# A change to a kernel

A Trainium2 kernel in raw Bass. Each change is traced through the code before it is run; then its result is given, and at the end why.

## The inputs

From the reference program:

~~~python
D_MODEL = 1024
BATCH = 1
SEQ = 256
DEPTH = 2
PLE_DIM = 256
D_MIX = D_MODEL
CONV_WIDTH = D_MIX // 4
CONV_GROUPS = 4
CONV_KERNEL = 31
SSD_WIDTH = D_MIX // 2
SSD_HEADDIM = 64
SSD_HEADS = SSD_WIDTH // SSD_HEADDIM
SSD_NGROUPS = 2
SSD_STATE = 128
SSD_CONV = 4
SSD_CHUNK = 128
MLA_HEADS = 4
MLA_NOPE_DIM = 64
MLA_ROPE_DIM = 32
MLA_V_DIM = D_MIX // 4 // MLA_HEADS
MLA_WIDTH = MLA_HEADS * MLA_V_DIM
MLA_Q_RANK = D_MODEL // 4
MLA_KV_RANK = D_MODEL // 8
ROPE_BASE = 10000.0
Q_BLOCK = 128
D_FF = 7 * D_MODEL // 2
N_EXPERTS = 8
TOP_K = 2
MOE_BLOCK = 128
N_DENSE = (DEPTH + 1) // 2
N_MOE = DEPTH // 2
CONV_IN = 2 * CONV_WIDTH
SSD_XBC = SSD_WIDTH + 2 * SSD_NGROUPS * SSD_STATE
IN_COLS = CONV_IN + SSD_WIDTH + SSD_XBC + SSD_HEADS + MLA_Q_RANK + MLA_KV_RANK + MLA_ROPE_DIM
RMS_EPS = 1e-6
LN_EPS = 1e-5
kernel_name = 'hybrid_conv_ssd_mla_moe_ple_trunk'
~~~

The reference program's inputs, by name, type and shape:

~~~text
x: float32 [1, 256, 1024]
p: float32 [2, 1, 256, 256]
positions: int32 [1, 256]
attn_norm_g: float32 [2, 1024]
w_in: float32 [2, 1024, 2472]
conv_dw_w: float32 [2, 31, 256]
conv_dw_b: float32 [2, 256]
conv_ln_g: float32 [2, 256]
conv_ln_b: float32 [2, 256]
ssd_conv_w: float32 [2, 4, 1024]
ssd_conv_b: float32 [2, 1024]
ssd_dt_bias: float32 [2, 8]
ssd_a_log: float32 [2, 8]
ssd_d: float32 [2, 8]
ssd_norm_g: float32 [2, 512]
mla_q_norm_g: float32 [2, 256]
mla_w_uq: float32 [2, 256, 384]
mla_kv_norm_g: float32 [2, 128]
mla_w_ukv: float32 [2, 128, 512]
w_out: float32 [2, 1024, 1024]
ffn_norm_g: float32 [2, 1024]
dense_w_gate: float32 [1, 1024, 3584]
dense_w_up: float32 [1, 1024, 3584]
dense_w_down: float32 [1, 3584, 1024]
moe_router: float32 [1, 1024, 8]
moe_w_gate: float32 [1, 8, 1024, 3584]
moe_w_up: float32 [1, 8, 1024, 3584]
moe_w_down: float32 [1, 8, 3584, 1024]
ple_norm_g: float32 [2, 1024]
ple_w_gate: float32 [2, 1024, 1024]
ple_w_proj: float32 [2, 256, 1024]
final_norm_g: float32 [1024]
~~~

## The kernel

This version passes the check below. Parts that the changes do not touch are left out, as marked.

~~~python
from contextlib import ExitStack
import numpy as np
import concourse.bass as bass
from concourse import mybir
F32 = mybir.dt.float32
F32R = mybir.dt.float32r
I32 = mybir.dt.int32
U32 = mybir.dt.uint32
ALU = mybir.AluOpType
ACT = mybir.ActivationFunctionType
AX = mybir.AxisListType
P = 128
D = 1024
KT = D // P
SEQ = 256
NT = SEQ // P
DEPTH = 2
# ... lines 18 to 25 left out
SCONV = 4
# ... lines 27 to 33 left out
QD = NOPE + ROPE
# ... lines 35 to 62 left out
HALF = CHUNK // 2
RUN = HALF // P
# ... lines 65 to 87 left out
    at, out = 0, {}
# ... lines 89 to 96 left out
CONST_AT, CONST_N = layout(CONST_PARTS)
LAYER_AT, LAYER_N = layout(LAYER_PARTS)
def trunk(nc, params, x, p, positions, w_in, w_uq, w_ukv, w_out, dense_g, dense_u, dense_d, router,
          moe_g, moe_u, moe_d, ple_g, ple_p, final_g, out):
    with ExitStack() as ctx:
        def sb(name, n, dt=F32):
            return ctx.enter_context(nc.sbuf_tensor(name, [P, n], dt))
        def sem(name):
            return ctx.enter_context(nc.semaphore(name))
        def shared(name, n, over, n_over):
            at = -(-nc.sbuf_base // 32) * 32
            buf = sb(name, n)
# ... lines 109 to 112 left out
        xs_b = sb("xs", NT * D)
# ... lines 114 to 116 left out
        par = sb("par", CONST_N + DEPTH * LAYER_N)
# ... lines 118 to 128 left out
        psum = ctx.enter_context(nc.psum_tensor("psum", [P, 8, 512], F32))
        h = h_b[:, :].rearrange("p (t d) -> p t d", t=NT)
        xs = xs_b[:, :].rearrange("p (t d) -> p t d", t=NT)
# ... lines 132 to 135 left out
        def lp(L, name, i=0, n=1):
            a = CONST_N + L * LAYER_N + LAYER_AT[name] + i
            return par[:, a:a + n]
        ident, tri, ones, group, iota = (const(n) for n in ("ident", "tri", "ones", "group", "iota"))
# ... lines 140 to 194 left out
        xg_hi = arena_b_r[:, 0:KT * P].rearrange("p (k s) -> p k s", k=KT)
        xg_lo = arena_b_r[:, KT * P:2 * KT * P].rearrange("p (k s) -> p k s", k=KT)
# ... lines 197 to 199 left out
        sg = gates_f[:, 0:D].rearrange("p (t c) -> p t c", t=2)
        hs = hs_f.rearrange("p (t c) -> p t c", t=2)
# ... lines 202 to 229 left out
        gfin = arena_a[:, 4 * SEQ:4 * SEQ + D]
# ... lines 231 to 243 left out
        rms = vt(2)
        rstd = vt(2)
# ... lines 246 to 271 left out
        loaded = [sem(f"loaded{s}") for s in range(SLOTS)]
        mloaded = [sem(f"mloaded{s}") for s in range(M_SLOTS)]
        ple_in = [sem(f"ple_in{c}") for c in range(4)]
        hi_ready, lo_ready, unit_used = sem("hi_ready"), sem("lo_ready"), sem("unit_used")
        x_hi_ready, y_hi_ready, conv_hi_ready, h_hi_ready, p_hi_ready = (sem(n) for n in (
            "x_hi_ready", "y_hi_ready", "conv_hi_ready", "h_hi_ready", "p_hi_ready"))
        moe_x_hi, heavy_h_hi = sem("moe_x_hi"), sem("heavy_h_hi")
        params_in, pos_in, wsmall_in = (sem(n) for n in ("params_in", "pos_in", "wsmall_in"))
# ... lines 280 to 285 stand in the diff
        h_ready, sumsq, ms_ready, rms_ready, xs_ready = (sem(n) for n in (
            "h_ready", "sumsq", "ms_ready", "rms_ready", "xs_ready"))
        conv_ready, csq_ready, chn_ready = (sem(n) for n in (
            "conv_ready", "csq_ready", "chn_ready"))
        (xtap_ready, xbc_ready, pads_ready) = (sem(n) for n in ("xtap_ready", "xbc_ready", "pads_ready"))
        (dtn_ready, dte_ready, dtu_ready, dtl_ready, nega_ready, adt_ready, acsd_ready, ea_ready,
         dec_ready, mix_ready, xdd_ready, ygz_ready, gss_ready, grm_ready, ytok_ready) = (
             sem(n) for n in ("dtn_ready", "dte_ready", "dtu_ready", "dtl_ready", "nega_ready", "adt_ready",
                              "acsd_ready", "ea_ready", "dec_ready", "mix_ready", "xdd_ready",
                              "ygz_ready", "gss_ready", "grm_ready", "ytok_ready"))
        (lss_ready, lrm_ready, qk_ready, score_ready, prob_ready, yT_ready) = (
            sem(n) for n in ("lss_ready", "lrm_ready", "qk_ready", "score_ready",
                             "prob_ready", "yT_ready"))
        (chosen_ready, dv_ready, ev_ready, flag_ready, sel_ready, selg_ready) = (sem(n) for n in (
            "chosen_ready", "dv_ready", "ev_ready", "flag_ready", "sel_ready", "selg_ready"))
        trig_arg, trig_ready = sem("trig_arg"), sem("trig_ready")
        dve_step, rstd_ready = sem("dve_step"), sem("rstd_ready")
        exact_ready = sem("exact_ready")
        class Banks:
            def __init__(self):
                self.full = [sem(f"full{b}") for b in range(8)]
                self.free = [sem(f"free{b}") for b in range(8)]
                self.count = [0] * 8
                self.uses = {}
            def fill(self, pe, name, b):
                if self.count[b]:
                    pe.wait_ge(self.free[b], self.count[b])
# ... lines 313 to 326 left out
        banks = Banks()
        g_full, g_free, u_full, u_free = (sem(n) for n in ("g_full", "g_free", "u_full", "u_free"))
        selgT_full, selgT_ready = sem("selgT_full"), sem("selgT_ready")
        lg_full, lg_free, lu_full, lu_free, lT_full, lT_ready = (sem(n) for n in (
            "lg_full", "lg_free", "lu_full", "lu_free", "lT_full", "lT_ready"))
        light_used, ld_full, lxg_full, lx_ready = (sem(n) for n in ("light_used", "ld_full", "lxg_full", "lx_ready"))
        yh_ready, yl_ready, lyh_ready, lyl_ready = (sem(n) for n in ("yh_ready", "yl_ready", "lyh_ready", "lyl_ready"))
        hT_full, hT_free, d_full, ysb_ready, sc_full, sc_free, xg_full, xg_free = (sem(n) for n in (
# ... lines 335 to 343 left out
        def after(k, s, n=1):
# ... lines 345 to 348 left out
        def body_of(i):
            return (START, 0) if isinstance(i, int) and i == 0 else (BODY, -LATER)
        def light_at(i, s):
            return (i, s - LATER) if s >= LATER else (i - 1, s - LATER + M_UNITS)
        def is_start(i, c):
            return isinstance(i, int) and i == 0 and c < LATER
        def ch_done(i, ch):
            return i * NCH + ch + 1
        def half_done(i, ch, half):
            return (i * NCH + ch) * 2 + half + 1
        def lT_done(i, n):
            return i * len(LIGHT_FILLS) + n + 1
        def hT_done(i, n):
            return i * HT_FILLS + n + 1
        def sc_done(i, n):
# ... lines 364 to 369 stand in the diff
        def d_done(i, half):
            return i * 2 + half + 1
        def turn_of(i, c):
# ... lines 373 to 448 left out
        def _(pe):
            mm, tr = nc.tensor.matmul, nc.tensor.transpose
# ... lines 451 to 467 left out
            def product(o, a, b, first, final):
                mm(o, a[0], b[0], start=first, stop=False)
                mm(o, a[0], b[1], start=False, stop=False)
                return mm(o, a[1], b[0], start=False, stop=final)
            def at(parts, *index):
                return tuple(x[index] for x in parts)
            ALLP = slice(None)
            xTp, pTp = (xT_hi, xT_lo), (pT_hi, pT_lo)
            def transpose_x(key, added=None, bank0=0, bs=range(4)):
                for b in bs:
                    o = banks.fill(pe, (key, b), bank0 + b)
                    for q in range(2):
                        for t in range(NT):
# ... lines 481 to 484 left out
                            if added:
                                last = tr(o[:, c:c + P], h[:, t, kt * P:kt * P + P], ident)
                            else:
                                last = mm(o[:, c:c + P], h[:, t, kt * P:kt * P + P], diag[:, t, :],
# ... lines 489 to 494 stand in the diff
                    pe.wait_ge(*xT_banks.pop(kt // 2))
            def channels_by_tokens(key, b):
                exact = EXACT[len(last_reader)]
                w = unit()
                o = banks.fill(pe, key, b)
                for m in range(2):
                    for kt in range(KT):
                        if exact:
                            if m == 0 and kt == 0:
                                pe.wait_ge(exact_ready, 2 * key[1] + 2)
                            last = mm(o[:, m * SEQ:m * SEQ + SEQ], w[:, kt, m * P:m * P + P], xT[kt],
                                      start=kt == 0, stop=kt == KT - 1)
                        else:
                            wait_xT(kt)
                            last = product(o[:, m * SEQ:m * SEQ + SEQ], at(w, ALLP, kt, slice(m * P, m * P + P)),
                                           at(xTp, ALLP, kt), kt == 0, kt == KT - 1)
# ... lines 511 to 539 left out
            def mixers(L):
# ... lines 541 to 567 left out
                for t in range(NT):
                    o = banks.fill(pe, ("kv", L, t), 4 + t)
                    mm(o, ckvT[:, t * P:t * P + P], wkv_b, start=True, stop=True).then_inc(
# ... lines 571 to 587 left out
                mm(o[:, 2 * SH:3 * SH], ones, adt[:, 0:SH], start=True, stop=True).then_inc(
# ... lines 589 to 672 left out
                mm(o, group, cacc.rearrange("p m s -> p (m s)"), start=True, stop=True).then_inc(
# ... lines 674 to 677 left out
                for t in range(NT):
                    for hd in range(MH):
                        c0 = (t * MH + hd) * VD
                        for b in range(t + 1):
                            last = mm(o[:, c0:c0 + VD], prT[t][:, hd, b, :], vs[:, b, hd, :], start=b == 0, stop=b == t)
                last.then_inc(banks.is_full(("pv", L)), 1)
                def gain_rows(half, b):
                    o = banks.fill(pe, ("gain", half), b)
                    for q in range(4):
                        last = mm(o[:, q * P:q * P + P], lp(L, "g_ffn", 4 * half + q).to_broadcast([P, P]), ident,
                                  start=True, stop=True)
                    last.then_inc(banks.is_full(("gain", half)), 1)
                if L == DEPTH - 1:
                    gain_rows(0, 3)
                def y_transposed(j, b):
                    key = ("yT", L, j)
                    o = banks.fill(pe, key, b)
                    for q in range(2):
                        m = 2 * j + q
# ... lines 697 to 702 stand in the diff
                o = banks.fill(pe, ("var", L), 5)
                mm(o, group, csq.rearrange("p m s -> p (m s)"), start=True, stop=True).then_inc(
                    banks.is_full(("var", L)), 1)
                if L == DEPTH - 1:
# ... lines 707 to 710 left out
                if L == DEPTH - 1:
# ... lines 712 to 714 left out
                for i, pair in enumerate(OUT_ORDER):
# ... lines 716 to 718 left out
                    elif i < 3:
# ... lines 720 to 796 left out
            for L in range(DEPTH):
                pe.wait_ge(xs_ready, 2 * (L + 1))
                transpose_x(("n", 3 * L))
                mixers(L)
# ... lines 801 to 806 stand in the diff
                    transpose_half(1, 1)
                    pe.wait_ge(*banks.taken(("pT", 1)))
                    pw = unit()
                    embedding(1, pw, 0, 0, 7)
                wait_xT(kt)
                for t in range(NT):
                    last = mm(lg[t][:, 0:NE], xr[kt][:, t * P:t * P + P], rt_v[:, kt, :], start=kt == 0, stop=kt == KT - 1)
# ... lines 814 to 819 left out
            mm(o[:, 0:3 * NE], tri_r[:, 0:P], counted[:, 0:3 * NE], start=True, stop=False)
            mm(o[:, 0:3 * NE], every, counted[:, 5 * NE:], start=False, stop=False)
            mm(o[:, 0:3 * NE], every, counted[:, 2 * NE:5 * NE], start=False, stop=True).then_inc(
# ... lines 823 to 826 left out
            for b in (6, 7):
                pe.wait_ge(banks.free[b], banks.count[b])
# ... lines 829 to 843 left out
            def scatter_heavy(n, b):
                t, half = divmod(n, 2)
                cols = slice(half * 512, half * 512 + 512)
                mm(psum[:, b, :], spread_of[0][:, t, :], heavy_y_hi[:, cols], start=True, stop=False)
                mm(psum[:, b, :], spread_of[0][:, t, :], heavy_y_lo[:, cols], start=False, stop=True).then_inc(sc_full, 1)
# ... lines 849 to 854 left out
            def spread(i, b=7):
# ... lines 856 to 860 left out
                for t in range(2 * NT):
                    last = tr(psum[:, b, t * P:t * P + P], selg[:, t, :], ident)
                last.then_inc(selgT_full, 1)
            def heavy_in(i, c):
# ... lines 865 to 867 left out
                    pe.wait_ge(lo_ready, turn_of(i, c) + 1)
                w = heavy_high(c), moe_low(ring_heavy(c, is_start(i, c)))
                if u == 0 and ch == 0 and kt % 2 == 0 and (kt % 4 == 0 or not is_start(i, c)):
# ... lines 871 to 880 stand in the diff
                            pe.wait_ge(ysb_ready, d_done(i - 1, b))
# ... lines 882 to 888 stand in the diff
                c = DOWN0 + j
                group, part = divmod(j, PARTS)
                pe.wait_ge(lo_ready, turn_of(i, c) + 1)
                w = heavy_high(c), moe_low(ring_heavy(c))
                for r, half, c0, n, a in pieces_of(part):
                    kt = RUN * group + r
                    ch, t = divmod(kt, 2 * RUN)
                    if j == 0 and c0 == 0 and r == 0:
                        pe.wait_ge(u_free, half_done(i, NCH - 1, half))
                    pe.wait_ge(hT_free, hT_done(i, HEAVY_FILLS.index((ch, t // 4 * 4, min(4, 2 * RUN - t // 4 * 4)))))
                    last = product(psum[:, half, c0:c0 + n], at((ehT_hi, ehT_lo), ALLP, kt), at(w, ALLP, slice(a, a + n)),
# ... lines 900 to 904 left out
            def light_in(i, c):
# ... lines 906 to 908 left out
                if c == 0:
                    pe.wait_ge(lx_ready, i + 1)
                if kt == 0 and u:
# ... lines 912 to 917 stand in the diff
                        a = half * HALF + b * 512
                        last = mm(psum[half * LIGHT:half * LIGHT + LIGHT, 4 + b, 0:n], xl[:, kt, :], w[:, a:a + n],
                                  start=kt == 0, stop=kt == KT - 1)
                last.then_inc((lg_full, lu_full)[u] if kt == KT - 1 else light_used, 1)
            def light_down(i, j, tail=False):
# ... lines 923 to 928 left out
                for r, half, c0, n, a in pieces_of(part):
                    kt = RUN * group + r
                    last = mm(psum[half * LIGHT:half * LIGHT + LIGHT, 2 if tail else 6, c0:c0 + n], elT(kt), w[:, a:a + n],
                              start=kt == 0, stop=kt == FKT - 1)
# ... lines 933 to 939 stand in the diff
                elif r:
                    pe.wait_ge(hT_free, hT_done(i, r - 1))
                for q in range(n):
                    c = (t0 + q) * P
                    last = tr(psum[:, 7, q * P:q * P + P], sg_f[:, c:c + P], ident)
                last.then_inc(hT_full, 1)
            def light_hidden(i, f, b=6):
                ch, r, n = LIGHT_FILLS[f]
                pe.wait_ge(lu_free, ch_done(i, ch))
                for q in range(n):
                    last = tr(psum[:, b, q * P:q * P + P], light_s[:, (r + q) * P:(r + q + 1) * P], ident)
                last.then_inc(lT_full, 1)
            def beside(i, last=False):
                behind = not (isinstance(i, int) and i == 0)
                for k, s in body_of(i)[0]:
# ... lines 955 to 1000 left out
                    elif s == 41 and not last:
                        pe.wait_ge(sel_ready, i + 3)
                        pe.wait_ge(u_free, half_done(i, NCH - 1, 1))
# ... lines 1004 to 1031 left out
            for b in range(8):
                pe.wait_ge(banks.free[b], banks.count[b])
# ... lines 1034 to 1048 left out
            def last_x(half):
                transpose_x(("n", 3 * DEPTH - 1), lambda t, half: (sc_free, sc_done(n_iter - 1, 4 + 2 * half + t)), 4,
                            (2 * half, 2 * half + 1))
            pe.wait_ge(lyh_ready, n_iter)
            pe.wait_ge(sc_free, sc_done(n_iter - 1, 3))
            for t in range(NT):
                scatter_light(t, light_y_hi, LAST_SCATTER[2 * t:2 * t + 2], False)
            pe.wait_ge(lyl_ready, n_iter)
# ... lines 1057 to 1062 stand in the diff
                    w = after_unit(2 * half + i, HALF_K)
                    for t in range(NT):
                        o = banks.fill(pe, keys[t], bs[t]) if i == 0 else psum[:, bs[t], :]
                        for q in range(HALF_K):
                            kt = HALF_K * i + q
                            wait_xT(kt)
                            last = product(o, at(xTp, ALLP, kt, slice(t * P, t * P + P)), at(w, ALLP, q),
# ... lines 1070 to 1072 left out
                        elif half == 0 and t == 0:
# ... lines 1074 to 1110 left out
        def _(sp):
            def load(g, src, k, n):
                sp.dma_start(raw(g, k * n).rearrange("p (k n) -> p k n", k=k), src).then_inc(loaded[g % SLOTS], 16)
            for t in range(NT):
                sp.dma_start(h[:, t, :], x[0, t * P:t * P + P, :]).then_inc(x_in[t], 16)
            sp.dma_start(par[:, :], params).then_inc(params_in, 16)
            for g, u in enumerate(before_moe):
                if g >= SLOTS:
                    sp.wait_ge(*last_reader[g - SLOTS])
                load(g, *u)
            def moe_load(m, src):
                sp.dma_start(moe_raw(m).rearrange("p (k n) -> p k n", k=1), src).then_inc(mloaded[m % M_SLOTS], 16)
            sp.wait_ge(flag_ready, 1)
# ... lines 1124 to 1127 left out
            def beside(i, heavy, light_before, light):
                order_of, base = body_of(i)
                for n, (k, s) in enumerate(order_of):
                    if n < M_SLOTS and isinstance(i, int) and i == 0:
                        for s_old in range(n * CHUNK // UNIT, (n * CHUNK + CHUNK - 1) // UNIT + 1):
                            sp.wait_ge(*last_reader[N0 - 1 - (N0 - 1 - s_old) % SLOTS])
                    else:
                        sp.wait_ge(*reader_at(i, n - M_SLOTS))
# ... lines 1136 to 1142 left out
            sp.wait_ge(flag_ready, 2)
            before_last = sp.value_load(order[0:1, 0:1], min_val=PAIRS - 2, max_val=2 * PAIRS - 2)
            last_pair, n_iter = before_last + 1, before_last + 2
            with sp.Fori(PAIRS - 3, before_last) as before:
# ... lines 1147 to 1149 left out
            for j in range(M_DOWNS):
                sp.wait_ge(*tail_back(n_iter, j, M_SLOTS))
                moe_load(j - M_DOWNS, expert_unit(*last, DOWN0 + j))
            for c, (src, k, n) in enumerate(after_moe):
                covered = ((c + 1) * UNIT - 1) // CHUNK
                sp.wait_ge(*light_reader(n_iter - 1, M_UNITS - M_SLOTS + covered))
                sp.dma_start(after_raw(c).rearrange("p (k n) -> p k n", k=k), src).then_inc(ple_in[c], 16)
# ... lines 1157 to 1166 stand in the diff
        def _(pool):
            pool.dma_start(pos_i[:, :], positions).then_inc(pos_in, 16)
            for L in range(DEPTH):
# ... lines 1170 to 1181 left out
            pool.wait_ge(ygz_ready, DEPTH)
# ... lines 1183 to 1188 left out
            pool.wait_ge(*banks.taken((("n", 3 * DEPTH - 1), 0)))
            pool.dma_start(gfin, final_g.rearrange("(a n) -> a n", a=1).to_broadcast([P, D])).then_inc(gfin_in, 16)
        @block.scalar
        def _(act):
            A = nc.scalar.activation
            def split(g):
# ... lines 1195 to 1197 left out
                A(high(g, sizes[g]), raw(g, sizes[g]), ACT.Copy).then_inc(hi_ready, 1)
            def moe_split(i, c, m):
                act.wait_ge(*moe_landed(m, i))
                act.wait_ge(*high_reader(i, c))
                A(heavy_high(c), moe_raw(m), ACT.Copy).then_inc(hi_ready, 1)
# ... lines 1203 to 1208 left out
            def square(k, i, quarters):
                t, half, there = quarters[i]
                act.wait_ge(*there)
                if i == 3:
                    act.wait_ge(sumsq, 4 * k + 1)
                A((router_squares if k == 3 * DEPTH - 2 else squares)[i % 3], h[:, t, half * 512:half * 512 + 512], ACT.Square,
                  accum_out=ss[:, 2 * t + half:2 * t + half + 1]).then_inc(sumsq, 1)
            def norm(k, quarters, squared=0):
                if k:
                    warm_up()
                for i in range(squared, 4):
                    square(k, i, quarters)
                roots(k, quarters)
            def roots(k, quarters):
# ... lines 1223 to 1226 left out
                for t in range(NT):
                    half = [b for a, b, _ in quarters if a == t][1]
                    A(rms[:, t:t + 1], ss[:, 2 * t + half:2 * t + half + 1], ACT.Sqrt, scale=1.0 / D,
                      bias=ms[:, t:t + 1]).then_inc(rms_ready, 1)
# ... lines 1231 to 1237 left out
            def take_pT(L):
                o = banks.filled(act, ("pT", L))
                A(pT_hi[L], o.rearrange("p (k s) -> p k s", k=2), ACT.Copy).then_inc(p_hi_ready, 1)
            def park(half, t):
                o = banks.filled(act, ("pp", 1, half, t))
                a = (2 * half + t) * 512
                A(parking[:, a:a + 512], o, ACT.Copy).then_inc(banks.is_free(("pp", 1, half, t)), 1)
            def mixers(L):
# ... lines 1246 to 1263 left out
                A(lrm[:, 2:4], lss[:, 2:4], ACT.Sqrt, scale=1.0 / KVRANK, bias=eps_rms).then_inc(lrm_ready, 1)
                def take_xbc(j):
                    o = banks.filled(act, ("xbc", L, j))
                    for q in range(2):
                        m = 2 * j + q
                        A(xbcT[:, m, :], o[:, q * SEQ:q * SEQ + SEQ], ACT.Copy,
                          scale=lp(L, "sw", m * SCONV + SCONV - 1))
                    A(xpad[:, 2 * j:2 * j + 2, SCONV - 1:], o.rearrange("p (m s) -> p m s", m=2), ACT.Copy).then_inc(
# ... lines 1272 to 1282 left out
                A(ckvT, o[:, 0:SEQ], ACT.Copy, scale=lp(L, "kvg")).then_inc(banks.is_free(("ckvT", L)), 1)
# ... lines 1284 to 1292 left out
                for t in range(NT):
                    o = banks.filled(act, ("q", L, t))
                    A(qf[:, t, :, :], o[:, 0:MH * QD].rearrange("p (h d) -> p h d", h=MH), ACT.Copy).then_inc(
                        banks.is_free(("q", L, t)), 1)
                for t in range(NT):
                    o = banks.filled(act, ("kv", L, t)).rearrange("p (h d) -> p h d", h=MH)
                    A(kf[:, t, :, 0:NOPE], o[:, :, 0:NOPE], ACT.Copy)
                    A(vs[:, t, :, :], o[:, :, NOPE:], ACT.Copy).then_inc(banks.is_free(("kv", L, t)), 1)
# ... lines 1301 to 1305 left out
                for name, buf in (("qT", qT), ("kT", kT)):
                    for t in range(NT):
                        o = banks.filled(act, (name, L, t))
                        A(buf[0:QD, :, t * P:t * P + P], o[0:QD, :].rearrange("p (h s) -> p h s", h=MH),
                          ACT.Copy).then_inc(banks.is_free((name, L, t)), 1)
                o = banks.filled(act, ("btok", L))
                A(btok.rearrange("p g n -> p (g n)"), o[:, 0:SG * SN], ACT.Copy).then_inc(
# ... lines 1313 to 1331 left out
                for j in range(3):
                    o = banks.filled(act, ("prT", L, j))
                    A(prT_f[:, j * 512:(j + 1) * 512], o, ACT.Copy).then_inc(banks.is_free(("prT", L, j)), 1)
                o = banks.filled(act, ("st", L))
                A(st, o, ACT.Copy).then_inc(banks.is_free(("st", L)), 1)
# ... lines 1337 to 1344 left out
                A(grm, gss, ACT.Sqrt, scale=SG / SSDW, bias=eps_rms).then_inc(grm_ready, 1)
# ... lines 1346 to 1348 left out
                def take_yT(j):
                    o = banks.filled(act, ("yT", L, j))
                    for q in range(2):
                        m = 2 * j + q
                        last = A(yT_hi[:, m, :], o[:, q * SEQ:q * SEQ + SEQ], ACT.Copy,
                                 scale=lp(L, "sng", m) if j < 2 else 1.0)
# ... lines 1355 to 1363 left out
                for m in range(2):
                    last = A(csq[:, m, :], cacc[:, m, :], ACT.Silu, scale=lp(L, "lng", m), bias=lp(L, "lnb", m))
                last.then_inc(conv_hi_ready, 1)
                act.wait_ge(conv_hi_ready, 2 * L + 1)
                A(yT_hi[:, 6:8, :], csq, ACT.Copy).then_inc(conv_hi_ready, 1)
                if L == DEPTH - 1:
                    for half in range(2):
                        o = banks.filled(act, ("gain", half))
                        A(gain_of[half], o, ACT.Copy).then_inc(banks.is_free(("gain", half)), 1)
# ... lines 1373 to 1377 left out
            for L in range(DEPTH):
                f = NF + L * FRONT1
                if L == 0:
                    norm(0, [(t, half, (x_in[t], 16)) for t, half in quarters])
# ... lines 1382 to 1388 stand in the diff
                    split(L * FRONT1 + g)
                mixers(L)
                warm_up()
                o_added = [(t, half, banks.taken(("o", L, t, half))) for half in range(2) for t in range(NT)]
                for half in range(2):
                    for i in range(2):
                        square(3 * L + 1, 2 * half + i, o_added)
                    if L == 0:
                        take_xT(3 * L + 1, L, "g_ffn", (2 * half, 2 * half + 1))
                    else:
                        o = banks.filled(act, (("n", 3 * L + 1), 2 * half))
                        for q in range(2):
                            last = A(xr[4 * half + q], o[:, q * SEQ:q * SEQ + SEQ], ACT.Copy, scale=lp(L, "g_ffn", 4 * half + q))
# ... lines 1402 to 1407 left out
                if L == 0:
                    act.wait_ge(rstd_ready, 1)
                    h_done = [(t, half, banks.taken(("d", t, half))) for t, half in quarters]
                    for c in range(EXPERT_UNITS):
                        cb = c // 4
                        if c < 4 * NCB and c % 4 == 1:
                            for t in range(NT):
# ... lines 1415 to 1417 left out
                                A(dsg[:, t, :], o, ACT.Silu, scale=rstd[:, t:t + 1]).then_inc(banks.is_free(("g", cb, t)), 1)
                        if c < EXPERT_UNITS - 1:
                            split(f + c + LEAD)
                        if (4 < c < 4 * NCB and c % 4 == 1) or c == 4 * NCB:
                            for t in range(NT):
                                o = banks.filled(act, ("hT", cb - 1, t))
                                A(hT_hi[:, 4 * cb - 4:4 * cb, t * P:t * P + P],
                                  o.rearrange("p (k s) -> p k s", k=4), ACT.Copy).then_inc(h_hi_ready, 1)
                else:
# ... lines 1427 to 1437 left out
                    def first_heavy(half):
                        act.wait_ge(xg_full, half + 1)
                        A(xg_hi[:, 4 * half:4 * half + 4, :],
                          psum[:, (6, 7)[half], :].rearrange("p (k s) -> p k s", k=4), ACT.Copy).then_inc(moe_x_hi, 1)
                    def first_light():
                        act.wait_ge(lxg_full, 1)
                        A(xl_f, psum[:, 5, :], ACT.Copy).then_inc(lx_ready, 1)
                    def take_rows(i, part):
# ... lines 1446 to 1448 left out
                        A(xl_next.rearrange("p (k s) -> p k s", k=KT)[:, kts, :], o[:, :, P:], ACT.Copy).then_inc(
                            moe_x_hi, 1)
                    def next_light(i):
                        act.wait_ge(moe_x_hi, xg_done(i, 3))
                        act.wait_ge(lu_full, ch_done(i - 1, NCH - 1))
                        A(xl_f, xl_next, ACT.Copy).then_inc(lx_ready, 1)
# ... lines 1455 to 1458 left out
                    def silu(i, ch):
                        act.wait_ge(g_full, ch_done(i, ch))
                        if ch:
                            act.wait_ge(u_free, half_done(i, ch - 1, 1))
                        flat = psum[:, 0:4, :].rearrange("p b c -> p (b c)")
                        for half in range(2):
                            cols = slice(half * HALF, half * HALF + HALF)
                            A(in_runs(sg_f[:, cols]), by_run(flat[:, cols]), ACT.Silu).then_inc(g_free, 1)
# ... lines 1467 to 1472 left out
                    def light_hi(i, f, b=6):
# ... lines 1474 to 1476 left out
                        A(elT_f[:, a:a + n * P], psum[:, b, 0:n * P], ACT.Copy).then_inc(lT_ready, 1)
                    def take_spread(i, b=7):
                        act.wait_ge(selgT_full, i + 1)
                        A(spread_r, psum[:, b, :], ACT.Copy).then_inc(selgT_ready, 1)
                    def heavy_hi(i, r):
# ... lines 1482 to 1484 left out
                        A(ehT_hi[:, kt:kt + n, :], psum[:, 7, 0:n * P].rearrange("p (k s) -> p k s", k=n),
                          ACT.Copy).then_inc(heavy_h_hi, 1)
                    def take_heavy_y(i):
                        for half in range(2):
                            act.wait_ge(d_full, d_done(i, half))
                            A(heavy_y[:, half * 512:half * 512 + 512], psum[:, half, :], ACT.Copy).then_inc(
                                ysb_ready, 1)
                    def heavy_y_parts(i):
                        act.wait_ge(ysb_ready, d_done(i, 1))
                        A(heavy_y_hi, heavy_y, ACT.Copy).then_inc(yh_ready, 1)
                    def take_light_y(i, b=6):
                        act.wait_ge(ld_full, i + 1)
                        A(light_y_hi, psum[:, b, :], ACT.Copy).then_inc(lyh_ready, 1)
# ... lines 1498 to 1500 left out
                    A(heavy_high(0)[:, 0:D], moe_raw(0)[:, 0:D], ACT.Copy).then_inc(first_hi, 1)
                    A(heavy_high(0)[:, D:], moe_raw(0)[:, D:], ACT.Copy).then_inc(hi_ready, 1)
# ... lines 1503 to 1552 left out
                    def after_split(n, c):
                        act.wait_ge(ple_in[c], 16)
                        act.wait_ge(*high_reader(n, c))
                        A(high(N0 + c), after_raw(c), ACT.Copy).then_inc(hi_ready, 1)
# ... lines 1557 to 1572 left out
                for i in range(4):
                    square(3 * L + 2, i, h_done)
                roots(3 * L + 2, h_done)
                act.wait_ge(rstd_ready, 2 * L + 2)
                h_added = [(t, half, (h_ready, 4 * L + 2 * half + t + 1)) for half in range(2) for t in range(NT)]
                def first_half_squares():
                    for i in range(2):
# ... lines 1580 to 1587 stand in the diff
                f = NF + EXPERT_UNITS
                if L == 0:
                    split(f + 3)
# ... lines 1591 to 1595 left out
                else:
                    after_split(n_iter, 3)
                    gates(0)
# ... lines 1599 to 1604 stand in the diff
            steps = [0]
            def step(ins):
                steps[0] += 1
                ins.then_inc(dve_step, 1)
                dve.wait_ge(dve_step, steps[0])
            def means_of(k, by_half=False):
                for t in range(NT):
                    i = t if by_half else 2 * t
                    dve.wait_ge(sumsq, 4 * k + i + 1)
                    V.tensor_scalar(ms[:, t:t + 1], ss[:, 2 * t:2 * t + 1], 1.0 / D, RMS_EPS, ALU.mult,
                                    ALU.add).then_inc(ms_ready, 1)
            def rstd_of(k):
                dve.wait_ge(rms_ready, NT * (k + 1))
                if k % 3:
                    V.reciprocal(rstd, rms).then_inc(rstd_ready, 1)
                    dve.wait_ge(rstd_ready, k - k // 3)
                else:
                    step(V.reciprocal(rstd, rms))
            def diagonals():
                for t in range(NT):
                    V.tensor_scalar(diag[:, t, :], ident, rstd[:, t:t + 1], None, ALU.mult).then_inc(xs_ready, 1)
# ... lines 1626 to 1688 left out
            def mixers(L):
# ... lines 1690 to 1800 left out
                scale = float(QD) ** -0.5
# ... lines 1802 to 1908 left out
            def embed(L, n_iter):
# ... lines 1910 to 1915 left out
                for half in range(2):
                    buf = sg if half == 0 else hs
                    for t in range(NT):
                        dve.wait_ge(*banks.taken(("pg", L, half, t)))
                        if L:
                            a = (2 * half + t) * 512
                            step(V.tensor_tensor(buf[:, t, :], fetched[:, a:a + 512], buf[:, t, :], ALU.mult))
                        else:
                            o = banks.filled(dve, ("pp", L, half, t))
# ... lines 1925 to 1932 stand in the diff
                dve.wait_ge(p_hi_ready, L + 1)
                o = banks.filled(dve, ("pT", L))
                rest(pT_lo[L], o.rearrange("p (k s) -> p k s", k=2), pT_hi[L]).then_inc(banks.is_free(("pT", L)), 1)
            def experts():
# ... lines 1937 to 1942 left out
                blocks = [slice(t * 8, t * 8 + 8) for t in range(NT)]
# ... lines 1944 to 1946 left out
                for t, c in enumerate(blocks):
# ... lines 1948 to 2026 left out
                def light_y_rest(i, b=6):
                    dve.wait_ge(lyh_ready, i + 1)
                    rest(light_y_lo, psum[:, b, :], light_y_hi).then_inc(lyl_ready, 1)
                def first_heavy(half):
                    dve.wait_ge(moe_x_hi, half + 1)
                    kts = slice(4 * half, 4 * half + 4)
                    rest(xg_lo[:, kts, :], psum[:, (6, 7)[half], :].rearrange("p (k s) -> p k s", k=4),
                         xg_hi[:, kts, :]).then_inc(xg_free, 1)
                def take_rows(i, part):
                    dve.wait_ge(moe_x_hi, xg_done(i, part))
                    kts = slice(2 * part, 2 * part + 2)
                    rest(xg_lo[:, kts, :], rows_of(XG_BANKS[part])[:, :, 0:P], xg_hi[:, kts, :]).then_inc(xg_free, 1)
                def by_run(v):
                    return v.rearrange("p (c r) -> p r c", r=RUN)
                def in_runs(v):
# ... lines 2042 to 2048 stand in the diff
                        v = in_runs(sg_f[:, cols])
                        V.tensor_tensor(v, by_run(flat[:, cols]), v, ALU.mult).then_inc(u_free, 1)
                def light_gated(i, ch):
# ... lines 2052 to 2054 left out
                    V.tensor_tensor(v, by_run(psum[:, 4:6, :].rearrange("p b c -> p (b c)")[:, 0:HALF]), v,
                                    ALU.mult).then_inc(lu_free, 1)
                def heavy_rest(i, r):
                    dve.wait_ge(heavy_h_hi, hT_done(i, r))
                    ch, t, n = HEAVY_FILLS[r]
                    kt = ch * 2 * RUN + t
                    rest(ehT_lo[:, kt:kt + n, :], psum[:, 7, 0:n * P].rearrange("p (k s) -> p k s", k=n),
# ... lines 2062 to 2166 left out
            for L in range(DEPTH):
# ... lines 2168 to 2218 left out
                        after_split(n_iter, 1 + half)
                means_of(3 * L + 2, by_half=L > 0)
                rstd_of(3 * L + 2)
# ... lines 2222 to 2233 stand in the diff
    mask = np.zeros((P, 2 * P))
    mask[:, P:] = np.where(i[:, None] >= i[None, :], 0.0, NEG)
    inv = np.float32(10000.0) ** (-np.arange(0, ROPE, 2, dtype=np.float32) / np.float32(ROPE))
# ... lines 2237 to 2249 left out
    for L in range(DEPTH):
# ... lines 2251 to 2272 left out
~~~

## The check

Each version is built for the chip and then run in the instruction-level simulator with its race detector on. The run must end, and the outputs must be finite and agree with the reference within bounds. A version can fail by a data race, a semaphore race, a deadlock, NaN or inf, wrong values, a read of memory that it has not written, or a refusal by the build. The simulator fills memory that was never written with NaN and refuses most reads of bytes that still belong to an earlier tile.

## Change 1, to the kernel above

~~~diff
--- before.py
+++ after.py
@@ -280,6 +280,7 @@
         x_in = [sem(f"x_in{t}") for t in range(NT)]
         ptok_in, last_ptok_in, gfin_in, out_ready, out_done = (sem(n) for n in (
             "ptok_in", "last_ptok_in", "gfin_in", "out_ready", "out_done"))
+        out_scaled, last_rstd, gained = sem("out_scaled"), sem("last_rstd"), sem("gained")
         table_in, eps_ready = sem("table_in"), sem("eps_ready")
         parked_out, fetched_in = sem("parked_out"), sem("fetched_in")
         first_hi, first_lo = sem("first_hi"), sem("first_lo")
@@ -364,6 +365,8 @@
             return i * 8 + n + 1
         def xg_done(i, part):
             return part // 2 + 1 if isinstance(i, int) and i == 0 else i * 4 + part - 1
+        def up_bank(i, ch):
+            return 4 if isinstance(i, int) and i == 0 and ch == 0 else 0
         XG_BANKS = (2, 3, 7, 6)
         def rows_of(b):
             return psum[:, b, 0:2 * ROWS].rearrange("p (k s) -> p k s", k=2)
@@ -489,6 +492,10 @@
                                           start=True, stop=True)
                     last.then_inc(banks.is_full((key, b)), 1)
                     xT_banks[b] = banks.taken((key, b))
+            def keep_running(n, b):
+                pe.wait_ge(banks.free[b], banks.count[b])
+                for _ in range(n):
+                    mm(psum[:, b, :], ident, par[:, 0:512], start=True, stop=True)
             xT_banks = {}
             def wait_xT(kt):
                 if kt // 2 in xT_banks:
@@ -697,6 +704,8 @@
                         for t in range(NT):
                             last = tr(o[:, q * SEQ + t * P:q * SEQ + t * P + P], ytok[:, t, m * P:m * P + P], ident)
                     last.then_inc(banks.is_full(key), 1)
+                if L == 0:
+                    keep_running(1, 3)
                 pe.wait_ge(*banks.taken(("pv", L)))
                 y_transposed(2, 0)
                 pe.wait_ge(csq_ready, L + 1)
@@ -801,6 +810,7 @@
                 if L == 0:
                     dense()
                     ple(0)
+                    keep_running(4, 4)
             lg = [banks.fill(pe, ("lg", t), t) for t in range(NT)]
             for kt in range(KT):
                 if kt == HALF_K:
@@ -871,10 +881,16 @@
                     pe.wait_ge(xg_free, xg_done(i, kt // 2))
                 if c == 0 and not in_halves:
                     pe.wait_ge(xg_free, xg_done(i, 1))
+                b0 = up_bank(i, ch) if u else 0
+                if b0 and kt == 0:
+                    pe.wait_ge(lx_ready, 1)
                 for b in range(4):
                     if kt == 0 and b < 2:
                         if u:
-                            pe.wait_ge(g_free, half_done(i, ch, b))
+                            if not b0:
+                                pe.wait_ge(g_free, half_done(i, ch, b))
+                        elif ch and up_bank(i, ch - 1):
+                            pe.wait_ge(g_free, half_done(i, ch - 1, b))
                         elif ch:
                             pe.wait_ge(u_free, half_done(i, ch - 1, b))
                         elif not in_halves:
@@ -882,7 +898,7 @@
                     if in_halves and b % 2 == 0:
                         pe.wait_ge(*((first_lo, 1), (lo_ready, S0 + 1))[b // 2])
                     cols = slice(b * 512, min(b * 512 + 512, CHUNK))
-                    last = product(psum[:, b, 0:cols.stop - cols.start], at((xg_hi, xg_lo), ALLP, kt), at(w, ALLP, cols),
+                    last = product(psum[:, b0 + b, 0:cols.stop - cols.start], at((xg_hi, xg_lo), ALLP, kt), at(w, ALLP, cols),
                                    kt == 0, kt == KT - 1)
                 last.then_inc((g_full, u_full)[u] if kt == KT - 1 else unit_used, 1)
             def heavy_down(i, j):
@@ -912,6 +928,8 @@
                     pe.wait_ge(lg_free, ch_done(i, ch))
                 elif kt == 0 and ch:
                     pe.wait_ge(lu_free, ch_done(i, ch - 1))
+                elif kt == 0 and up_bank(i, 0):
+                    pe.wait_ge(u_free, half_done(i, 0, 1))
                 w = moe_raw(m)
                 for b, n in ((0, 512), (1, HALF - 512)):
                     for half in range(2):
@@ -933,7 +951,7 @@
                 last.then_inc(ld_full if j == M_DOWNS - 1 else light_used, 1)
             def heavy_hidden(i, r):
                 ch, t0, n = HEAVY_FILLS[r]
-                pe.wait_ge(u_free, half_done(i, ch, (t0 + n - 1) // RUN))
+                pe.wait_ge(u_free, half_done(i, ch, 1 if up_bank(i, ch) else (t0 + n - 1) // RUN))
                 later = not (isinstance(i, int) and i == 0)
                 if r in (0, 4) and later:
                     pe.wait_ge(sc_free, sc_done(i - 1, {0: 3, 4: 7}[r]))
@@ -1057,6 +1075,7 @@
             for t in range(NT):
                 scatter_light(t, light_y_lo, LAST_SCATTER[2 * t:2 * t + 2], True)
             last_x(0)
+            keep_running(3, 3)
             for half in range(2):
                 keys, bs = [("pg", 1, half, t) for t in range(NT)], ((4, 5), (6, 7))[half]
                 for i in range(2):
@@ -1157,10 +1176,10 @@
             sp.wait_ge(ysb_ready, d_done(n_iter - 1, 1))
             sp.wait_ge(parked_out, 16)
             sp.dma_start(fetched, parked).then_inc(fetched_in, 16)
-            for t in range(NT):
-                for half in range(2):
-                    sp.wait_ge(out_ready, 2 * t + half + 1)
-                    c = slice(half * 512, half * 512 + 512)
+            for half in range(2):
+                c = slice(half * 512, half * 512 + 512)
+                for t, there in enumerate((out_ready, out_scaled)):
+                    sp.wait_ge(there, half + 1)
                     sp.dma_start(out[0, t * P:t * P + P, c], xs[:, t, c]).then_inc(out_done, 16)
             sp.wait_ge(out_done, 16 * 2 * NT)
         @block.gpsimd
@@ -1382,7 +1401,7 @@
                     act.wait_ge(params_in, 16)
                     split(0)
                 else:
-                    norm(3 * L, h_added, squared=2)
+                    norm(3 * L, h_added, squared=3)
                     split(FRONT1 + 1)
                 take_xT(3 * L, L, "g_attn")
                 for g in range(1 + L, 4):
@@ -1580,8 +1599,8 @@
                         square(3 * L + 3, i, h_added)
                 def gates(half):
                     for t in range(NT):
-                        if L == DEPTH - 1 and half and t:
-                            square(3 * DEPTH, 2, h_added)
+                        if half and t:
+                            square(3 * L + 3, 2, h_added)
                         o = banks.filled(act, ("pg", L, half, t))
                         buf = sg if half == 0 else hs
                         A(buf[:, t, :], o, ACT.Sigmoid, scale=rstd[:, t:t + 1]).then_inc(banks.is_free(("pg", L, half, t)), 1)
@@ -1599,6 +1618,10 @@
                     first_half_squares()
                     gates(1)
             norm(3 * DEPTH, h_added, squared=3)
+            act.wait_ge(last_rstd, 1)
+            act.wait_ge(gained, 4)
+            for half, buf in enumerate((sg, hs)):
+                A(xs[:, 1, half * 512:half * 512 + 512], buf[:, 1, :], ACT.Copy, scale=rstd[:, 1:2]).then_inc(out_scaled, 1)
         @block.vector
         def _(dve):
             V = nc.vector
@@ -1925,8 +1948,14 @@
                             V.tensor_tensor(buf[:, t, :], o, buf[:, t, :], ALU.mult).then_inc(
                                 banks.is_free(("pp", L, half, t)), 1)
                             dve.wait_ge(*banks.taken(("pp", L, half, t)))
-                        v = h[:, t, half * 512:half * 512 + 512]
+                        cols = slice(half * 512, half * 512 + 512)
+                        v = h[:, t, cols]
                         V.tensor_tensor(v, v, buf[:, t, :], ALU.add).then_inc(h_ready, 1)
+                        if L:
+                            if half == t == 0:
+                                dve.wait_ge(gfin_in, 16)
+                            dve.wait_ge(h_ready, 4 * L + 2 * half + t + 1)
+                            V.tensor_tensor(buf[:, t, :], v, gfin[:, cols], ALU.mult).then_inc(gained, 1)
                     if L == 0 and half == 0:
                         split(f + 4)
             def take_pT(L):
@@ -2042,7 +2071,7 @@
                     return v.rearrange("p (r c) -> p r c", r=RUN)
                 def gated(i, ch):
                     dve.wait_ge(u_full, ch_done(i, ch))
-                    flat = psum[:, 0:4, :].rearrange("p b c -> p (b c)")
+                    flat = psum[:, up_bank(i, ch):up_bank(i, ch) + 4, :].rearrange("p b c -> p (b c)")
                     for half in range(2):
                         dve.wait_ge(g_free, half_done(i, ch, half))
                         cols = slice(half * HALF, half * HALF + HALF)
@@ -2222,12 +2251,13 @@
                 embed(L, n_iter)
             k = 3 * DEPTH
             means_of(k, by_half=True)
-            rstd_of(k)
-            dve.wait_ge(gfin_in, 16)
-            for t in range(NT):
-                for c in (slice(0, 512), slice(512, D)):
-                    V.scalar_tensor_tensor(out=xs[:, t, c], in0=h[:, t, c], scalar=rstd[:, t:t + 1], in1=gfin[:, c],
-                                           op0=ALU.mult, op1=ALU.mult).then_inc(out_ready, 1)
+            dve.wait_ge(rms_ready, NT * (k + 1))
+            V.reciprocal(rstd, rms).then_inc(last_rstd, 1)
+            dve.wait_ge(last_rstd, 1)
+            dve.wait_ge(gained, 4)
+            for half, buf in enumerate((sg, hs)):
+                V.tensor_scalar(xs[:, 0, half * 512:half * 512 + 512], buf[:, 0, :], rstd[:, 0:1], None,
+                                ALU.mult).then_inc(out_ready, 1)
 def _constants():
     i = np.arange(P)
     group = (i[:, None] // 64 == i[None, :] // 64) / np.float32(64)
~~~

### Trace

1. The hunks, in order.
 - New semaphores `out_scaled`, `last_rstd`, `gained`.
 - `up_bank(i, ch)` returns 4 only for integer i=0, ch=0.
 - `keep_running(n, b)` writes PSUM bank b from `ident` and `par[:, 0:512]`. It is called with (1,3), (4,4) and (3,3).
 - `heavy_in` moves the first up product to banks 4..7 and changes its waits. `light_in` gains a wait on `u_free`. `heavy_hidden` waits for half 1 where the bank moved. `gated` reads the moved banks.
 - The output DMAs are reordered, half outermost, on `out_ready` and `out_scaled`.
 - Layer 1's `norm` starts at square 3, and `gates` performs square 2 in both layers.
 - `embed` for L=1 writes `h * gfin` into sg/hs, with `gained`. ACT scales token tile 1 and DVE tile 0 into `xs`.

2. `keep_running` operands. `ident` and `par` are both F32, the output is 512 fp32, one bank, and start=True on each. `par` starts with the constants. `ident`, `tri`, `ones` and `group` are matmul operands or compared masks of 128 columns each, so 512 columns plausibly exist and were loaded. PE has already used `ident` before the first call. The results are never read. A later fill is on PE, where the Trainium skill states that matmuls complete in program order, and its start=True clears the bank's bits. These operands close.

3. `keep_running(1, 3)` and `(4, 4)`. Each waits `banks.free[b] >= banks.count[b]`, so the last counted reader is done. Does that reader need later PE work? The first call is before the wait on ("pv", L), and the second follows `ple(0)`. The unprinted assignments decide this; no printed line makes a cycle.

4. `keep_running(3, 3)` follows `last_x(0)`. Does `free[3]` cover the MoE uses of bank 3? No, those use g/u and xg semaphores, and any scatter there sc. Gate/up reads of banks 0..3 are finished: PE has already waited for `sc_free` of the last iteration at 3, behind all hidden tiles. The remaining question is `LAST_SCATTER`. `last_x(0)` waits `sc_free` at index 4 and 5, so both half-0 tiles are read. Index 6 and 7, the half-1 tiles, may still be unread. If bank 3 held one, this would be a race. `LAST_SCATTER` is not printed. The half-1 banks cannot be 4 or 5, because `last_x(0)` writes those; 6 and 7 fit, because `last_x(1)` waits for half 1. This remains a risk without a deciding line.

5. Up product at i=0, ch=0. Gate ch 0 goes to banks 0..3. Up now goes to 4..7 with no `g_free` wait, since it no longer overwrites the gate. Who else had 4..7? `first_heavy` reads banks 6 and 7 on ACT and DVE. PE waited `xg_free` 1 and 2 during the gate (kt 0 and kt 4), and DVE's increment itself follows `moe_x_hi`. `first_light` reads bank 5 on ACT; the new `lx_ready` 1 covers it. Bank 4 was formerly written by light unit 0 behind the same `lx_ready`, so earlier uses are ordered at that point.

6. Gate ch 1, i=0. It overwrites 0..3, which only `silu(0,0)` reads. The new branch waits `g_free` at `half_done(0,0,0)=1` and then 2. Half 0 is columns 0..HALF-1, and bank 0 belongs wholly to half 0; banks from 1 on wait for half 1. This is correct. Up ch 1 has `b0=0` and waits `g_free` 3 and 4. `silu(0,1)` still waits `u_free` 2.

7. Is `gated(0,0)` consistent? It waits `u_full` 1, reads `psum[:, 4:8]`, waits `g_free` per half, and increments `u_free` 1 and 2. For ch 1 it reads 0..3. For a loop register i, `up_bank` gives 0 on both sides.

8. Next writers of 4..7. Light gate ch 0 writes 4 and 5 after `u_free` 2. `light_hidden` in bank 6 waits `lu_free`, hence later. `heavy_hidden` in bank 7 waits half 1, `u_free` 2: this is needed because half 1's reads extend into banks 5..7. The gate's `u_free` wait could deadlock only if PE issues light unit 0 before heavy up ch 0 ends. `light_at` delays the light units by `LATER`, and START holds the opening turns; LATER is not printed. `spread(0)` also uses bank 7 by default, with its turn unprinted. No printed line puts either inside the up product.

9. Later iterations. Gate ch 0 with i>0 takes the old branches: ch is 0, so neither ch branch applies. Gate ch 1 with i>0 has `up_bank(i,0)=0` and uses `u_free`. Nothing changes there.

10. Square 2 in layer 0. `gates(1)`, t=1, runs `square(3, 2)`, which waits `h_ready` 3, the add of half 1, t=0. DVE needs the gate of (1,0), issued on ACT beforehand, and the pp tile. Does pp(1,0) need ACT's later t=1 gate? Only if it shared pg(1,1)'s bank; those assignments are omitted. Layer 1 had this same order, though with parked pp. Count: squares 0, 1, 2 then 3 keep `sumsq` at 13..16 for k=3. `square` 3 reuses scratch 0 after `sumsq` 13. `norm(3, squared=3)` matches, so nothing is squared twice.

11. `ss` slot 1 (t=0, half=1) is overwritten by square 2. Its former reader, the Sqrt bias chain of k=2, ran earlier on ACT and is behind `rstd_ready`. This closes.

12. The embed tail. `gfin_in` 16 is awaited at half=t=0 before the first read. Pool issues that DMA after ("n",5) fill 0, in bank 4, is taken, before the gates, so there is no cycle from this line. The DMA already ran beside the use of sg and hs, so `gfin` must be disjoint from them. DVE waits `h_ready` 4L+2·half+t+1 = 5..8 before reading `v`; the writes into `buf` come after that same add, which also read `buf`. `gained` reaches 4. ACT squares read h only, a read beside a read.

13. Final scaling. ACT's Sqrts raise `rms_ready`, so its gate reads of `rstd` precede DVE's reciprocal. Both engines wait `last_rstd` 1 and `gained` 4. `xs` tile 0 is written by DVE and tile 1 by ACT, at disjoint columns, each from sg/hs with `rstd[:, t]`. h·gfin·rstd equals the old product up to rounding. ACT Copy with a [P,1] scale is the passing form used for q and ckv. `out_ready` 1, 2 and `out_scaled` 1, 2 each come from one engine; four DMAs give 64 = 16·2·NT.

14. Forecast: the printed waits cover each moved access. The riskiest new access is the up product in bank 5, closed by `pe.wait_ge(lx_ready, 1)`. The remaining doubt is the bank of the last `keep_running` against `LAST_SCATTER`, then the unprinted order of the opening turns. The version is expected to pass.

Verdict before the run: it passes the check (chance of passing: 74 in 100).

### Result

The version passed the check. It also gave the right result on a Trainium2 chip.

## Why change 1 passed

A near version failed with a data race:

~~~text
PsumBankConflict: PSUM bank conflict (core 0): PE WRITE(psum) and the earlier DVE READ(psum) both use PSUM bank 7, partitions 0-31, and nothing orders them: the earlier instruction is DVE instruction #647 and engine PE is only synchronized with DVE instructions through #646.
Prior Instruction I-13219 : DVE TensorTensor wait:S[g_free]>=2 out=[dt.float32@arena_b_set+2944:[[7760, 128], [1, 896]]] in=[dt.float32@psum_set+2944:[[4096, 128], [1, 7], [7, 128]], dt.float32@arena_b_set+2944:[[7760, 128], [1, 896]]] op=AluOpType.mult  update:S[u_free]++1
[cut]
~~~

From that version to this one:

~~~diff
--- before.py
+++ after.py
@@ -952,5 +952,5 @@
             def heavy_hidden(i, r):
                 ch, t0, n = HEAVY_FILLS[r]
-                pe.wait_ge(u_free, half_done(i, ch, (t0 + n - 1) // RUN))
+                pe.wait_ge(u_free, half_done(i, ch, 1 if up_bank(i, ch) else (t0 + n - 1) // RUN))
                 later = not (isinstance(i, int) and i == 0)
                 if r in (0, 4) and later:
~~~

The easiest place to break was bank 7 at the first iteration. `up_bank(0, 0)` is 4, so `gated(0, 0)` now reads `psum[:, 4:8]`. The message's half-1 read starts at element 2944 = 4·512 + 896 and covers 7·128 = 896 elements, 2944 to 3839, in banks 5, 6 and 7. `heavy_hidden` transposes into `psum[:, 7, ...]`.

The near version waited on half `(t0 + n - 1) // RUN`. With RUN = 7, a fill of at most four tiles from t0 = 0 gives 3 // 7 = 0, so PE waited only for `u_free` 1. The message matches: PE is ordered through DVE #646, likely the half-0 multiply, but not #647, which reads bank 7. Before the move, up results lay in banks 0 to 3, so that half-wise wait sufficed for bank 7.

The tested version waits for half 1 whenever `up_bank(i, ch)` is nonzero, that is `u_free` 2. The deciding rule is in the message and in the Trainium skill's page on PSUM: two engines must be ordered by bank and quadrant, not address. The page calls such an overlap a hardware error on the chip; the near version there is not run. The tested version passed both the simulator and the chip.

The trace in hindsight. The forecast was right. Step 8 decided it: it tied bank 7 to `heavy_hidden`, `u_free` 2 and half-1 reads in banks 5..7, all confirmed by the recount. Step 14 ranked bank 5 as riskiest, though the near run's conflict was in bank 7.

Step 13's "the passing form used for q and ckv" is printed only for ckv: the printed `qf` Copy has no scale; the `ckvT` Copy has `scale=lp(L, "kvg")`.

Steps 2, 3, 4, 8 and 10 rested partly on left-out constants, bank assignments, `LAST_SCATTER` or `LATER`. The pass settles, for the simulator's run, that bank 3 was not in conflict and that no cycle arose from the opening turns or from square 2 in layer 0.

To carry over. When a result moves to other PSUM banks, list the banks each half's read spans and check every other engine's next write into each of them, including waits written for the old placement. Here a half-wise wait that was enough for banks 0 to 3 was too early for bank 7.
